# A change to a kernel

A Trainium2 kernel in raw Bass. Each change is traced through the code before it is run; then its result is given, and at the end why.

## The inputs

From the reference program:

~~~python
D_MODEL = 2048
BATCH = 1
SEQ = 256
DEPTH = 1
CHUNK = 64
N_MIXERS = 2
EPS = 1e-6
GLA_HEADS = 4
GLA_KEY_WIDTH = D_MODEL // 2
GLA_VAL_WIDTH = D_MODEL
GLA_DK = GLA_KEY_WIDTH // GLA_HEADS
GLA_DV = GLA_VAL_WIDTH // GLA_HEADS
GLA_GATE_RANK = 16
GLA_GATE_TEMP = 16.0
GLA_IN_WIDTH = 2 * GLA_KEY_WIDTH + 2 * GLA_VAL_WIDTH + GLA_GATE_RANK
S5_WIDTH = D_MODEL // 2
S5_GROUP = 16
S5_GROUPS = S5_WIDTH // S5_GROUP
S5_STATE = 64
S5_DT_MIN = 1e-3
S5_DT_MAX = 1e-1
S5_EIG_CLIP = -1e-4
MLP_HIDDEN = 4 * D_MODEL
D_MIX = D_MODEL
SB_WIDTH = D_MIX // 2
LRU_WIDTH = D_MIX - SB_WIDTH
SB_HEAD_DIM = 128
SB_HEADS = SB_WIDTH // SB_HEAD_DIM
LRU_BLOCKS = 8
LRU_BLOCK_DIM = LRU_WIDTH // LRU_BLOCKS
CONV_WIDTH = 4
LRU_C = 8.0
Q_BLOCK = 128
D_IN = 4 * SB_WIDTH + 2 * LRU_WIDTH
_drawn_inputs = setup_inputs
def setup_inputs(seed=0):
    out = dict(first_inputs(seed))
    for name, value in second_inputs(seed + 1).items():
        if name != "x":
            out[name + "_2"] = value
    return out
def setup_inputs(seed=0):
    import zlib
    import numpy as np
    out = dict(_drawn_inputs(seed))
    spreads = {}
    factors = {'gla_norm': 3.004,
     'gla_o_norm': 6.191,
     'mlp_norm': 3.675,
     'norm_gain_2': 3.952,
     'q_norm_gain_2': 8.0,
     'k_norm_gain_2': 8.0,
     'conv_b_2': 4.145,
     'lru_b_a_2': 64.0,
     'lru_b_x_2': 40.338}
    for name, (base, spread) in spreads.items():
        noise = np.random.default_rng([zlib.crc32(name.encode()), seed]).standard_normal(out[name].shape)
        drawn = base * np.exp(spread * noise) if base else spread * noise
        out[name] = __import__('jax').numpy.asarray(drawn.astype(out[name].dtype))
    for name, factor in factors.items():
        out[name] = (out[name] * factor).astype(out[name].dtype)
    return out
~~~

## The kernel

This version passes the check below. Parts that the changes do not touch are left out, as marked.

~~~python
import concourse.bass as bass
from concourse import mybir
from contextlib import ExitStack
F32 = mybir.dt.float32
F32R = mybir.dt.float32r
ALU = mybir.AluOpType
ACT = mybir.ActivationFunctionType
AX = mybir.AxisListType
P = 128
D = 2048
S = 256
TT = S // P
KT = D // P
N = 512
CK = 2
CH = KT // CK
RING = 4
EPS = 1e-6
CHUNK = 64
GH = 4
GDK = 256
RANK = 16
LOW = 32 + RANK
HD = 128
SH = 8
LRU_C = 8.0
CONV = 4
MLP_BLOCKS = 4
KINDS = "kkqq" + "vr" * GH + "oooo" + ("uuuu" + "dddd") * (MLP_BLOCKS - 1) + "uuuuDDDD" \
    + "xxKKQQVVggll" + "ffff"
PANELS = len(KINDS)
FIRST_O = KINDS.index("o")
FIRST_U = KINDS.index("u")
FIRST_DL = KINDS.index("D")
FIRST_X = KINDS.index("x")
FIRST_F = KINDS.index("f")
ST_X, ST_O, ST_MLP, ST_FIN, ST_N2, ST_KQ, ST_ALL = 0, 1, 5, 6, 7, 8, 12
ST_WIDTH = [TT] * ST_KQ + [TT * 4] * (ST_ALL - ST_KQ)
CONV_TAPS = ({5: (3, 2), 6: (1, 0)}, {5: (3,), 6: (2,), 12: (1,), 13: (0,)})
def count(kinds, p):
    return sum(k in kinds for k in KINDS[:p + 1])
def groups_before(turn):
    turned = sum(KINDS[q] in "qrouDxKQgl" for q in range(min(turn - 1, PANELS)))
    return CH + (4 if turn > 2 else 0) + 2 * turned
def turned(done):
    return done - CH if done <= groups_before(FIRST_U + 1) else done - CH - 2 * KINDS.count("u")
def first_bank(t):
    block = (t - FIRST_U) // 8
    in_mlp = FIRST_U <= t < FIRST_X
    if in_mlp and KINDS[t] == "u":
        return 4 * ((t + block + 1) % 2)
    return 2 * (t % 2) + (4 if in_mlp and block % 2 == 0 else 0)
def turn_bank(t, g):
    return g if t == FIRST_U else 4 + g
def gate_bank(i):
    return 6 + (i + 1) % 2 if i < 2 else 2 + i
def lru_step(t, c, j):
    return CH * (t - FIRST_X - 2 - j) + c - 8 * j
def gated_block_kernel(nc, weights, x, x_turned, columns, w_gate_low, w_gate_up, gla_b_gate, gla_o_norm,
                       final_norm, q_norm_gain_2, k_norm_gain_2, lru_w_a_2, lru_w_x_2, out):
    ctx = ExitStack()
    with ctx:
        def sb(name, shape, dt=F32):
            return ctx.enter_context(nc.sbuf_tensor(name, shape, dt))
        def sem(name):
            return ctx.enter_context(nc.semaphore(name))
        raw = sb("raw", [P, RING, CK, N])
        w_hi = sb("w_hi", [P, RING, CK, N], F32R)
        w_lo = sb("w_lo", [P, RING, CK, N], F32R)
        xa = sb("xa", [P, KT, 2, S], F32R)
        xb = sb("xb", [P, KT, 2, S], F32R)
        xa_hi, xa_lo = xa[:, :, 0, :], xa[:, :, 1, :]
        xb_hi, xb_lo = xb[:, :, 0, :], xb[:, :, 1, :]
        h = sb("h", [P, TT, D])
        stage = sb("stage", [P, 2, TT, N])
# ... lines 76 to 83 left out
        par = sb("par", [P, P])
        qk_gain = sb("qk_gain", [P, 4])
# ... lines 86 to 91 left out
        ARENA = 16384
# ... lines 93 to 97 left out
        def room(start, *dims):
            size = 1
            for n in dims:
                size *= n
            v = arena[:, start:start + size]
            if len(dims) == 2:
                v = v.rearrange("p (a b) -> p a b", b=dims[1])
            if len(dims) == 3:
                v = v.rearrange("p (a b c) -> p a b c", b=dims[1], c=dims[2])
            return v
# ... lines 108 to 134 left out
        PAD = CONV - 1
# ... lines 136 to 150 left out
        banks = ctx.enter_context(nc.psum_tensor("banks", [P, 8, N], F32))
        tp, aux = banks[:, 4:6, :], banks[:, 6:8, :]
        def acc(t, tt):
            return banks[:, first_bank(t) + tt, :]
        def acc_both(t):
            return banks[:, first_bank(t):first_bank(t) + TT, :]
        raw_in = [sem(f"raw_in{i}") for i in range(RING)]
        hi_ready, lo_ready = sem("hi_ready"), sem("lo_ready")
        chunk_used = sem("chunk_used")
        acc_read_act, acc_read_dve = sem("acc_read_act"), sem("acc_read_dve")
        stage_act, stage_dve = sem("stage_act"), sem("stage_dve")
        tp_ready = sem("tp_ready")
        tp_hi, tp_lo = sem("tp_hi"), sem("tp_lo")
        par_in = sem("par_in")
        xt_in = [sem(f"xt_in{i}") for i in range(CH)]
        x_in = [sem(f"x_in{i}") for i in range(TT)]
        first_in, first_hi, first_lo = sem("first_in"), sem("first_hi"), sem("first_lo")
        gain_in, up_in, wg_in = sem("gain_in"), sem("up_in"), sem("wg_in")
        bias_in = sem("bias_in")
        consts, pool_chain = sem("consts"), sem("pool_chain")
        ms_ready, rs_ready = sem("ms_ready"), sem("rs_ready")
        sq_ready = sem("sq_ready")
        act_chain, dve_chain = sem("act_chain"), sem("dve_chain")
        wg_hi, wg_lo = sem("wg_hi"), sem("wg_lo")
# ... lines 175 to 199 left out
        out_ready, half_done = sem("out_ready"), sem("half_done")
        out_sent = [sem(f"out_sent{i}") for i in range(2)]
        def stage_z(b):
            return stage[:, b, :, :].rearrange("p t (a s) -> p (t a) s", s=S)
        def stage_u(b, g):
            return stage_z(b)[:, 2 * g:2 * g + 2, :]
        def woven(w, slot, k):
            return w[:, slot, :, k * S:(k + 1) * S].rearrange("p a b -> p b a")
        def unwoven(m):
            return m.rearrange("p j (b a) -> p j a b", a=TT)
        def by_tile(m):
            return m.rearrange("p j (a b) -> p j a b", a=TT)
        x_v = x[0].rearrange("(t p) d -> p t d", p=P)
        out_v = out[0].rearrange("(t p) d -> p t d", p=P)
        x_t = room(0, KT, S)
        C_GLA, C_MLP, C_N2, C_CONV, C_LAM, C_BA, C_BX, C_CB = 0, 16, 48, 64, 96, 104, 112, 120
        R1S, R1H, R2, R2H, RF2, T0, T1, RM2 = 0, 2, 4, 6, 8, 10, 12, 14
        Q_X, Q_O, Q_M, Q_F, Q_N, Q_KQ = 0, 2, 10, 18, 26, 40
        L_SP, L_NEG, L_BA, L_BX, L_T = 0, 8, 16, 24, 32
        block = ctx.enter_context(nc.Block())
        @block.sync
        def _(sp):
            def load(n):
                if n >= RING:
                    sp.wait_ge(lo_ready, n - RING + 1)
                sp.dma_start(raw[:, n % RING, :, :], weights[n]).then_inc(raw_in[n % RING], 16)
            for k, arrived in ((0, first_in), (1, raw_in[0])):
                sp.dma_start(raw[:, 0, :, k * S:(k + 1) * S], weights[0, :, :, k * S:(k + 1) * S]).then_inc(arrived, 16)
            sp.dma_start(x_t[:, CK:2 * CK, :], x_turned[:, CK:2 * CK, :]).then_inc(xt_in[1], 16)
            for n in range(1, CH):
                load(n)
                if n + 1 < CH:
                    k = CK * (n + 1)
                    sp.dma_start(x_t[:, k:k + CK, :], x_turned[:, k:k + CK, :]).then_inc(xt_in[n + 1], 16)
                if n == RING - 1:
                    sp.dma_start(wg_raw, w_gate_low).then_inc(wg_in, 16)
            load(CH)
            for tt in range(TT):
                load(CH + 1 + tt)
                sp.dma_start(h[:, tt, :], x_v[:, tt, :]).then_inc(x_in[tt], 16)
            for n in range(CH + 1 + TT, CH * PANELS):
                load(n)
            sp.wait_ge(out_ready, 7)
            sp.dma_start(out_v[:, 0, 3 * N:4 * N], stage[:, 1, 0, :]).then_inc(out_sent[1], 16)
            for half in range(2):
                sp.wait_ge(out_ready, 8 + half)
                cols = slice(half * S, (half + 1) * S)
                sp.dma_start(out_v[:, 1, 3 * N:4 * N][:, cols], stage[:, 1, 1, cols]).then_inc(out_sent[1], 16)
            sp.wait_ge(out_sent[0], 16 * TT * 2)
            sp.wait_ge(out_sent[1], 16 * (2 * TT + 1))
        @block.gpsimd
        def _(pool):
            steps = [0]
            def link(ins):
                steps[0] += 1
                ins.then_inc(pool_chain, 1)
                pool.wait_ge(pool_chain, steps[0])
            def triangle(m, value, op, base=0):
                link(pool.memset(m, value))
                link(pool.affine_select(out=m, in_=m, compare_op=op, fill=0.0, base=base,
                                        pattern=[[-1, P]], channel_multiplier=1))
# ... lines 261 to 272 left out
            triangle(draft[:, 0, :], -1.0, ALU.is_ge)
            triangle(draft[:, 1, :], -2.0 ** 100, ALU.is_ge)
            pool.tensor_copy(ident_r[:, :], ident[:, :])
            pool.tensor_copy(below[:, :], draft[:, 0, :])
            pool.tensor_copy(neg_mask[:, :], draft[:, 1, :])
            pool.memset(neg_ones[:, :].bitcast(F32), -1.0).then_inc(consts, 1)
            pool.dma_start(qk_gain[:, 0:1], q_norm_gain_2[0].rearrange("(p a) -> p a", a=1)).then_inc(gain_in, 16)
            pool.dma_start(qk_gain[:, 1:2], k_norm_gain_2[0].rearrange("(p a) -> p a", a=1)).then_inc(gain_in, 16)
            pool.wait_ge(chunk_used, 3)
            pool.dma_start(w_up_gate[0:LOW, :], w_gate_up).then_inc(up_in, 16)
            pool.wait_ge(chunk_used, CH - 2)
            pool.dma_start(b_gate, gla_b_gate[0].partition_broadcast(P)).then_inc(bias_in, 16)
            pool.wait_ge(chunk_used, CH)
            pool.dma_start(o_gain[:, :], gla_o_norm[0].partition_broadcast(P)).then_inc(gain_in, 16)
            def power(i):
                pool.wait_ge(ms_ready, i + 1)
                w = ST_WIDTH[i]
                pool.tensor_tensor(rs[:, i, 0:w], ms[:, i, 0:w], neg_half[:, 0:w], ALU.pow)\
                    .then_inc(rs_ready, 1)
            pool.wait_ge(consts, 3)
            for i in range(ST_MLP):
                power(i)
            pool.wait_ge(chunk_used, CH * (FIRST_O + 1))
            pool.wait_ge(tp_lo, groups_before(FIRST_O + 1))
            pool.dma_start(fin_gain, final_norm.partition_broadcast(P)).then_inc(late_in, 16)
            pool.dma_start(lru_w[:, 0, :, :], lru_w_a_2[0].rearrange("g i j -> i g j")).then_inc(late_in, 16)
# ... lines 299 to 302 left out
        def _(pe):
            def operand(kind):
                return (xa_hi, xa_lo) if kind in "kqvruxKQVgl" else (xb_hi, xb_lo)
            def multiply(t, c):
                if c == 0:
                    if t == FIRST_U:
                        pe.wait_ge(o_read, GH)
                        pe.wait_ge(tp_lo, groups_before(t))
                    if t >= 2:
                        for s, kinds in ((acc_read_act, "kqvruxKQVgl"), (acc_read_dve, "kqvouDdxKQVf")):
                            pe.wait_ge(s, count(kinds, t - 2))
                first = KINDS[t] != KINDS[t - 1] and KINDS[t] in "oudDxf" or t == 0
                if first:
                    if t == 0:
                        pe.wait_ge(tp_lo, c + 1)
                    else:
                        src = {"o": FIRST_O - 8 + 1 + 2 * (c // 2), "u": FIRST_U - 4 + c // 2}
                        pe.wait_ge(tp_lo, groups_before(src.get(KINDS[t], t - 4 + c // 2) + 1) + c % 2 + 1)
                pe.wait_ge(lo_ready, CH * t + c + 1)
                if KINDS[t] == "u":
                    multiply_up(t, c).then_inc(chunk_used, 1)
                    return
                for k in range(CK):
                    for tt in range(TT):
                        last = multiply_tile(t, c, k, tt)
                last.then_inc(chunk_used, 1)
            def multiply_tile(t, c, k, tt):
                slot, kt = (CH * t + c) % RING, CK * c + k
                xh, xl = operand(KINDS[t])
                o = acc(t, tt)
                xs = slice(tt * P, (tt + 1) * P)
                pe.matmul(o, xh[:, kt, xs], woven(w_hi, slot, k), start=kt == 0, stop=False)
                pe.matmul(o, xh[:, kt, xs], woven(w_lo, slot, k), start=False, stop=False)
                return pe.matmul(o, xl[:, kt, xs], woven(w_hi, slot, k), start=False, stop=kt == KT - 1)
            def multiply_last():
                t, first = PANELS - 1, CH - 2
                for c in range(first, CH):
                    pe.wait_ge(lo_ready, CH * t + c + 1)
                    for k in range(CK):
                        last = multiply_tile(t, c, k, 0)
                last.then_inc(half_done, 1)
                for c in range(first, CH):
                    for k in range(CK):
                        last = multiply_tile(t, c, k, 1)
                    last.then_inc(chunk_used, 1)
            def multiply_up(t, c):
                slot, own = (CH * t + c) % RING, first_bank(t)
                for w, width in ((w_hi, 2 * S), (w_lo, S)):
                    for k in range(CK):
                        kt = CK * c + k
                        for j in range(N // P):
                            last = pe.matmul(banks[:, own + j, 0:width], w[:, slot, k, j * P:(j + 1) * P],
                                             xa[:, kt, 0:width // S, :].rearrange("p h (a b) -> p h b a", a=TT),
                                             start=w is w_hi and kt == 0, stop=w is w_lo and kt == KT - 1)
                return last
            def multiply_first():
                for kt, rounded, rest in ((0, first_hi, first_lo), (1, hi_ready, lo_ready)):
                    for xs, ws, ready, n in ((xa_hi, w_hi, rounded, 1), (xa_lo, w_hi, tp_lo, 1), (xa_hi, w_lo, rest, 1)):
                        if kt == 0 and ws is w_hi and xs is xa_hi:
                            pe.wait_ge(tp_hi, 1)
                        pe.wait_ge(ready, n)
                        for tt in range(TT):
                            last = pe.matmul(acc(0, tt), xs[:, kt, tt * P:(tt + 1) * P], woven(ws, 0, kt),
                                             start=kt == 0 and ws is w_hi and xs is xa_hi, stop=False)
                last.then_inc(chunk_used, 1)
            def multiply_next(c):
                pe.wait_ge(tp_hi, c + 1)
                pe.wait_ge(hi_ready, c + 1)
                for xs, ws in ((xa_hi, w_hi), (xa_lo, w_hi), (xa_hi, w_lo)):
                    if xs is xa_lo:
                        pe.wait_ge(tp_lo, c + 1)
                    if ws is w_lo:
                        pe.wait_ge(lo_ready, c + 1)
                    for k in range(CK):
                        kt = CK * c + k
                        for tt in range(TT):
                            last = pe.matmul(acc(0, tt), xs[:, kt, tt * P:(tt + 1) * P], woven(ws, c, k),
                                             start=False, stop=False)
                last.then_inc(chunk_used, 1)
            def group(bank, it_wait, src, swapped=0):
                if it_wait is not None:
                    pe.wait_ge(tp_hi, it_wait)
                    pe.wait_ge(tp_lo, it_wait)
                for k in range(2):
                    for tt in range(TT):
                        at = 2 * k + (tt ^ swapped)
                        last = pe.transpose(banks[:, bank, at * P:(at + 1) * P], src(k, tt), ident[:, :])
                last.then_inc(tp_ready, 1)
            def turn_panel(t):
                q = t - 1
# ... lines 393 to 400 left out
                    def src(k, tt):
                        f = 2 * g + k
                        if kind in "oD":
                            j = (q - KINDS.index(kind)) * 4 + f
                            return h[:, tt, j * P:(j + 1) * P]
                        return stage[:, q % 2, tt, f * P:(f + 1) * P]
                    group(turn_bank(t, g), groups_before(t) + g - 1, src, swapped=int(kind == "Q"))
            def gate_low():
                pe.wait_ge(wg_lo, 1)
                pe.wait_ge(tp_lo, CH)
                for kt in range(KT):
                    for i, xs in enumerate((xa_hi, xa_lo)):
                        last = pe.matmul(aux[0:LOW, 0, 0:S], gate_w[:, kt, :],
                                         xs[:, kt, :].rearrange("p (a b) -> p b a", a=TT),
                                         start=kt == 0 and i == 0, stop=kt == KT - 1 and i == 1)
                last.then_inc(low_ready, 1)
            def gate_up(i):
                tt, half = divmod(i, 2)
                if i == 0:
                    pe.wait_ge(low_out, 1)
                    pe.wait_ge(up_in, 16)
                pe.matmul(banks[:, gate_bank(i), :], g_low[0:LOW, tt * P:(tt + 1) * P],
                          w_up_gate[0:LOW, half * N:(half + 1) * N], start=True, stop=True)\
                    .then_inc(gate_ready, 1)
            def span_sums():
                pe.wait_ge(log_ready, 2)
                for k in range(8):
                    for tt in range(TT):
                        last = pe.matmul(aux[:, 0, k * 7:(k + 1) * 7], log_a[:, tt, k * P:(k + 1) * P],
                                         spans[:, tt, :], start=tt == 0, stop=tt == 1)
                last.then_inc(span_ready, 1)
            def suffix_sums(i):
                tt, half = divmod(i, 2)
                if i == 0:
                    pe.wait_ge(gate_out, 4)
                if i == 1:
                    pe.wait_ge(decay_ready, 1)
                if i >= 2:
                    pe.wait_ge(suf_out, i - 1)
                pe.matmul(aux[:, (i + 1) % 2, :], suffix[:, :], log_a[:, tt, half * N:(half + 1) * N],
                          start=True, stop=True).then_inc(suf_ready, 1)
            def turn_keys(g):
                g0 = groups_before(2)
                if g == 0:
                    pe.wait_ge(keys_ready, 2)
                group(4 + g % 2, g0 + g - 1, lambda k, tt: keys[:, tt, (2 * g + k) * P:(2 * g + k + 1) * P])
# ... lines 447 to 468 left out
            def gla_out(hd):
                pe.wait_ge(vals_act, hd + 1)
                pe.wait_ge(vals_dve, hd + 1)
                if hd == 0:
                    pe.wait_ge(sc_act, GH)
                    pe.wait_ge(sc_dve, GH)
                else:
                    pe.wait_ge(o_read, hd)
                pe.matmul(aux[:, 0, :], scores[:, hd, 0:P], vals[:, 0, :], start=True, stop=True)
                pe.matmul(aux[:, 1, :], scores[:, hd, P:2 * P], vals[:, 0, :], start=True, stop=False)
                pe.matmul(aux[:, 1, :], scores[:, hd, 2 * P:3 * P], vals[:, 1, :], start=False, stop=True)\
                    .then_inc(o_ready, 1)
            def lru_gates(b):
                pe.wait_ge(conv_ready, b // 4 + 1)
                if b >= 2:
                    pe.wait_ge(lru_th, b - 1)
                else:
                    pe.wait_ge(late_in, 48)
                for i in range(2):
                    last = pe.matmul(aux[:, b % 2, i * S:(i + 1) * S], lru_w[:, i, b, :],
                                     conv[:, b % 4, :], start=i == 0, stop=True, skip_group_check=True)
                last.then_inc(lru_mm, 1)
# ... lines 491 to 507 left out
            def sb_breaks(h0):
                pair = (h0, h0 + 1)
                for hd in pair:
                    pe.wait_ge(sp_out, hd + 1)
                    for part in (sp_hi, sp_lo):
                        pe.matmul(aux[:, hd % 2, 0:384], below[:, :], part[:, hd % 2, :], start=False, stop=False,
                                  skip_group_check=True)
                for hd in pair:
                    for part in (sp_hi, sp_lo):
                        last = pe.matmul(aux[:, hd % 2, 0:P], neg_ones[:, :], part[:, hd % 2, S:S + P], start=False,
                                         stop=part is sp_lo, skip_group_check=True)
                    last.then_inc(lw_ready, 1)
            def sb_values(h0):
                for hd in (h0, h0 + 1):
                    pe.wait_ge(w_out_s, hd + 1)
                    pe.wait_ge(v2_act, hd // 4 + 1)
                    pe.wait_ge(v2_dve, hd // 4 + 1)
                    b = aux[:, hd % 2, :]
                    w = wts[:, hd % 2, :]
                    v = slice(hd * P, (hd + 1) * P)
                    pe.matmul(b[:, 0:S], v2[:, 0, v], w[:, 0:S], start=True, stop=False, skip_group_check=True)
                    pe.matmul(b[:, 0:P], v2[:, 1, v], w[:, S:S + P], start=False, stop=True,
                              skip_group_check=True).then_inc(y_ready, 1)
# ... lines 531 to 584 left out
            def keep_running(n):
                for _ in range(n):
                    pe.transpose(aux[:, 0, 0:P], ident[:, :], ident[:, :])
# ... lines 588 to 591 left out
        def panel_done(eng, t):
            eng.wait_ge(chunk_used, CH * t)
        @block.scalar
        def _(act):
            steps = [0]
            def link(ins):
                steps[0] += 1
                ins.then_inc(act_chain, 1)
                act.wait_ge(act_chain, steps[0])
            def split_hi(t, c):
                n = CH * t + RING + c
                if n >= CH * PANELS:
                    return
                act.wait_ge(raw_in[n % RING], 16 * ((CH * t + RING + c) // RING + 1))
                act.wait_ge(chunk_used, CH * t + c + 1)
                act.activation(w_hi[:, n % RING, :, :], raw[:, n % RING, :, :], ACT.Copy)\
                    .then_inc(hi_ready, 1)
            def split_turned(g):
                act.wait_ge(xt_in[g], 16)
                for k in range(2 * g, 2 * g + 2):
                    ins = act.activation(xa_hi[:, k, :], x_t[:, k, :], ACT.Copy, scale=par[:, C_GLA + k:C_GLA + k + 1])
                ins.then_inc(tp_hi, 1)
            def split_x(bank, dst, k0, gain, wait):
                act.wait_ge(tp_ready, turned(wait))
                src = banks[:, bank, :].rearrange("p (a b) -> p a b", b=S)
                if gain is None:
                    act.activation(dst[:, k0:k0 + 2, :], src, ACT.Copy).then_inc(tp_hi, 1)
                    return
                for k in range(2):
                    ins = act.activation(dst[:, k0 + k, :], src[:, k, :], ACT.Copy,
                                         scale=par[:, gain + k0 + k:gain + k0 + k + 1])
                ins.then_inc(tp_hi, 1)
            def move_first(dst, done, scale=1.0):
                act.wait_ge(tp_ready, turned(done))
                act.activation(dst, tp[:, 0, :].rearrange("p (a b) -> p a b", b=S), ACT.Copy,
                               scale=scale).then_inc(tp_hi, 1)
                act.wait_ge(tp_hi, done)
                act.sem_inc(tp_hi, 1)
            def squares(src, tt, col, junk_to):
                act.activation(junk_to, src, ACT.Square, accum_out=sums[:, col:col + 1])\
                    .then_inc(sq_ready, 1)
                sq_count[0] += 1
                act.wait_ge(sq_ready, sq_count[0])
            sq_count = [0]
            def before(t, c):
# ... lines 637 to 724 left out
                if prev and prev in "qroDx" and c == (4 if prev == "D" or prev == "r" and t < FIRST_O else 3):
                    for g in range(2):
                        G = groups_before(t) + g + 1
# ... lines 728 to 818 left out
                for j in range(2):
                    step = lru_step(t, c, j)
                    if step == 3:
                        act.wait_ge(lru_th, 4 * j + 4)
                        for i in range(4):
# ... lines 824 to 827 left out
                            last = act.activation(lru_u[:, i, :], th_r[:, i, :], ACT.Tanh, bias=sp4, scale=sp4)
                        last.then_inc(lru_exp, 1)
                    if step == 5:
                        act.wait_ge(lru_sq, j + 1)
                        act.activation(lru_u, lru_u, ACT.Sqrt, scale=0.25).then_inc(lru_root, 1)
                if prev and prev in "KQ" and c == 1:
                    act.wait_ge(kq_sq, q - 50 + 1)
                    act.activation(sq2, stage[:, b, :, :], ACT.Square).then_inc(kq_red, 1)
                if 55 <= t <= 58:
                    if c == 1:
# ... lines 838 to 849 left out
                                .then_inc(w_out_s, 1)
            def run(t):
                for c in range(CH):
                    before(t, c)
                    if t < PANELS:
                        split_hi(t, c)
            act.dma_start(par[:, :], columns).then_inc(par_in, 16)
            act.dma_start(x_t[:, 0:CK, :], x_turned[:, 0:CK, :]).then_inc(xt_in[0], 16)
            act.wait_ge(pool_chain, 2)
            act.activation(sums[:, 79:80], ident[:, 0:1], ACT.Copy)
            act.wait_ge(par_in, 16)
            split_turned(0)
            for k, arrived, done in ((0, first_in, first_hi), (1, raw_in[0], hi_ready)):
                act.wait_ge(arrived, 16)
                own = slice(k * S, (k + 1) * S)
                act.activation(w_hi[:, 0, :, own], raw[:, 0, :, own], ACT.Copy).then_inc(done, 1)
            for n in range(1, RING):
                split_turned(n)
                act.wait_ge(raw_in[n], 16)
                act.activation(w_hi[:, n, :, :], raw[:, n, :, :], ACT.Copy).then_inc(hi_ready, 1)
            for t in range(PANELS + 1):
                run(t)
        @block.vector
        def _(dve):
            steps = [0]
            def link(ins):
                steps[0] += 1
                ins.then_inc(dve_chain, 1)
                dve.wait_ge(dve_chain, steps[0])
            def split_lo(t, c):
                n = CH * t + RING + c
                if n >= CH * PANELS:
                    return
                dve.wait_ge(hi_ready, CH * t + RING + c + 1)
                dve.tensor_tensor(w_lo[:, n % RING, :, :], raw[:, n % RING, :, :],
                                  w_hi[:, n % RING, :, :].bitcast(F32), ALU.subtract).then_inc(lo_ready, 1)
            def rest_turned(g):
                dve.wait_ge(tp_hi, g + 1)
                for k in range(2 * g, 2 * g + 2):
                    ins = dve.scalar_tensor_tensor(
                        out=xa_lo[:, k, :], in0=x_t[:, k, :], scalar=par[:, C_GLA + k:C_GLA + k + 1],
                        in1=xa_hi[:, k, :].bitcast(F32), op0=ALU.mult, op1=ALU.subtract)
                ins.then_inc(tp_lo, 1)
            def rest_x(bank, hi, lo, k0, gain, wait):
                dve.wait_ge(tp_hi, wait)
                src = banks[:, bank, :].rearrange("p (a b) -> p a b", b=S)
                if gain is None:
                    dve.tensor_tensor(lo[:, k0:k0 + 2, :], src, hi[:, k0:k0 + 2, :].bitcast(F32),
                                      ALU.subtract).then_inc(tp_lo, 1)
                    return
                for k in range(2):
                    ins = dve.scalar_tensor_tensor(
                        out=lo[:, k0 + k, :], in0=src[:, k, :],
                        scalar=par[:, gain + k0 + k:gain + k0 + k + 1],
                        in1=hi[:, k0 + k, :].bitcast(F32), op0=ALU.mult, op1=ALU.subtract)
                ins.then_inc(tp_lo, 1)
            def move_second(dst, done, scale=None):
                dve.wait_ge(tp_lo, done - 2)
                dve.sem_inc(tp_lo, 1)
                dve.wait_ge(tp_ready, turned(done))
                src = tp[:, 1, :].rearrange("p (a b) -> p a b", b=S)
                if scale is None:
                    dve.tensor_copy(dst, src).then_inc(tp_lo, 1)
                else:
                    dve.tensor_scalar(dst, src, scale, None, ALU.mult).then_inc(tp_lo, 1)
            def mean(i, src, width):
                dve.tensor_scalar(ms[:, i, 0:ST_WIDTH[i]], src, 1.0 / width, EPS, ALU.mult, ALU.add)\
                    .then_inc(ms_ready, 1)
            def half_panel(t, dst, scale):
                panel_done(dve, t)
                dve.tensor_scalar(dst, acc(t - 1, 1), scale, None, ALU.mult)\
                    .then_inc(acc_read_dve, 1)
                dve.wait_ge(acc_read_dve, count("kqvouDdxKQVf", t - 1))
# ... lines 923 to 937 left out
            def before(t, c):
# ... lines 939 to 941 left out
                if c == 0 and t:
# ... lines 943 to 972 left out
                    if prev and prev in "odD":
# ... lines 974 to 983 left out
                        else:
                            for tt in range(TT):
                                last = dve.scalar_tensor_tensor(
                                    out=hj[:, tt, :], in0=acc(q, tt), scalar=scl[:, RM2 + tt:RM2 + tt + 1],
                                    in1=hj[:, tt, :], op0=ALU.mult, op1=ALU.add)
                            last.then_inc(h_added, 1)
                        dve.wait_ge(h_added, count("odD", t - 1))
                        dve.sem_inc(acc_read_dve, 1)
# ... lines 992 to 1014 left out
                    if prev and prev in "gl":
                        dve.wait_ge(silu_act, count("rgl", q))
                        dve.scalar_tensor_tensor(out=stage[:, b, :, :], in0=stage[:, b, :, :], scalar=1.0,
                                                 in1=zt2, op0=ALU.add, op1=ALU.mult).then_inc(stage_dve, 1)
                    if prev == "f":
                        j = q - FIRST_F
                        if j >= 2:
                            dve.wait_ge(out_sent[j % 2], 16 * TT)
                        whole, left, right = slice(0, N), slice(0, S), slice(S, N)
                        if t < PANELS:
                            panel_done(dve, t)
                        else:
                            dve.wait_ge(half_done, 1)
                        for tt, cols in ((0, whole), (1, whole)) if t < PANELS else ((0, whole), (1, left), (1, right)):
                            if t == PANELS and tt == 1:
                                panel_done(dve, t)
                            dve.scalar_tensor_tensor(
                                out=stage[:, b, tt, cols], in0=h[:, tt, j * N:(j + 1) * N][:, cols],
                                scalar=rs[:, ST_FIN, tt:tt + 1], in1=acc(q, tt)[:, cols],
                                op0=ALU.mult, op1=ALU.add).then_inc(out_ready, 1)
                        if t < PANELS:
                            dve.wait_ge(out_ready, TT * (j + 1))
                            dve.sem_inc(acc_read_dve, 1)
                if prev == "D" and c == 1:
                    j = q - FIRST_DL
                    if j == 0:
# ... lines 1041 to 1045 left out
                if prev == "u" and c == 2:
                    for g in range(2):
                        k = 4 * ((q - FIRST_U) % 4) + 2 * g
                        dve.wait_ge(tp_hi, groups_before(t) + g + 1)
                        dve.tensor_tensor(xb_lo[:, k:k + 2, :], stage_u(b, g),
                                          xb_hi[:, k:k + 2, :].bitcast(F32), ALU.subtract).then_inc(tp_lo, 1)
                if prev and prev in "qroDx" and c == (4 if prev == "D" or prev == "r" and t < FIRST_O else 3):
                    for g in range(2):
                        G = groups_before(t) + g + 1
# ... lines 1055 to 1226 left out
                for j in range(2):
# ... lines 1228 to 1237 left out
                    if step == 7:
                        dve.wait_ge(lru_root, j + 1)
                        link(dve.tensor_tensor(th_i, lru_u, th_i, ALU.mult))
                        for i in range(4):
                            ins = dve.tensor_tensor_scan(lru_h[:, 4 * j + i, :], lru_a[:, i, :],
                                                         th_i[:, i, :], 0.0, ALU.mult, ALU.add)
                        ins.then_inc(lru_done, 1)
                if prev and prev in "KQ":
                    i = q - 50
# ... lines 1247 to 1257 left out
                if 55 <= t <= 58:
                    if c in (1, 2):
# ... lines 1260 to 1266 left out
                        dve.tensor_tensor(sp_lo[:, i, :], soft_sp[:, i, :], sp_hi[:, i, :].bitcast(F32),
                                          ALU.subtract).then_inc(sp_out, 1)
                    if c == 6:
                        for hd in (2 * (t - 55), 2 * (t - 55) + 1):
                            dve.wait_ge(y_ready, hd + 1)
                            dve.tensor_copy(y_t[:, hd, P:S], aux[:, hd % 2, 0:P])
                            dve.tensor_copy(y_t[:, hd, 0:P], aux[:, hd % 2, P:S]).then_inc(y_out, 1)
            def run(t):
                for c in range(CH):
                    before(t, c)
                    if t < PANELS:
                        split_lo(t, c)
            dve.wait_ge(par_in, 16)
            rest_turned(0)
            for k, rounded, done in ((0, first_hi, first_lo), (1, hi_ready, lo_ready)):
                dve.wait_ge(rounded, 1)
                own = slice(k * S, (k + 1) * S)
                dve.tensor_tensor(w_lo[:, 0, :, own], raw[:, 0, :, own], w_hi[:, 0, :, own].bitcast(F32),
                                  ALU.subtract).then_inc(done, 1)
            for n in range(1, RING):
                rest_turned(n)
                dve.wait_ge(hi_ready, n + 1)
                dve.tensor_tensor(w_lo[:, n, :, :], raw[:, n, :, :], w_hi[:, n, :, :].bitcast(F32),
                                  ALU.subtract).then_inc(lo_ready, 1)
            for t in range(PANELS + 1):
                run(t)
_OUT = (1, S, D)
def lay_out(a):
    import numpy as np
    def panels(w, first, count):
        k, n = w.shape[0] // D, count * N
        w = w[:, first:first + n].reshape(k, CH, CK, P, count, N)
        return w.transpose(0, 4, 1, 3, 2, 5).reshape(-1, P, CK, N)
    def woven(w, first, count):
        chunks = panels(w, first, count)
        return chunks.reshape(-1, P, CK, N // 2, 2).transpose(0, 1, 4, 2, 3).reshape(-1, P, 2, CK * N // 2)
    gla_in, in_2 = a["gla_w_in"][0], a["w_in_2"][0]
    keys_at, vals_at, gates_at = GH * GDK, 2 * GH * GDK, 2 * GH * GDK + D
    parts = [woven(gla_in, keys_at, 2), woven(gla_in, 0, 2)]
    for j in range(GH):
        parts += [woven(gla_in, vals_at + j * N, 1), woven(gla_in, gates_at + j * N, 1)]
    parts.append(woven(a["gla_w_out"][0], 0, 4))
    for b in range(MLP_BLOCKS):
        parts.append(panels(a["mlp_w_up"][0], b * D, 4))
        parts.append(woven(a["mlp_w_down"][0][b * D:(b + 1) * D], 0, 4))
    parts += [woven(in_2, first, 2) for first in (4096, 1024, 0, 2048, 3072, 5120)]
    parts.append(woven(a["w_out_2"][0], 0, 4))
    columns = np.concatenate([np.reshape(a[name], (-1, P)) for name in (
        "gla_norm", "mlp_norm", "final_norm", "norm_gain_2", "conv_w_2", "lru_lambda_2", "lru_b_a_2",
        "lru_b_x_2", "conv_b_2")]).T
    w_low = gla_in[:, gates_at + D:].reshape(KT, P, RANK).transpose(1, 0, 2)
    w_up = np.zeros((LOW, GH * GDK), np.float32)
    w_up[0:RANK] = w_up[LOW - RANK:] = a["gla_w_gate_up"][0]
    x_turned = a["x"][0].T.reshape(KT, P, S).transpose(1, 0, 2)
    return dict(weights=np.concatenate(parts), x=a["x"], x_turned=x_turned, columns=columns, w_gate_low=w_low,
                w_gate_up=w_up, **{name: a[name] for name in (
                    "gla_b_gate", "gla_o_norm", "final_norm", "q_norm_gain_2", "k_norm_gain_2", "lru_w_a_2",
                    "lru_w_x_2")})
def kernel(**inputs):
    import numpy as np
    import concourse.bacc as bacc
# ... lines 1328 to 1331 left out
    for name, a in laid.items():
        a = np.ascontiguousarray(a)
        arrays[f"in_{name}"] = a
        args.append(nc.dram_tensor(f"in_{name}", a.shape, F32, kind="ExternalInput").ap())
    out = nc.dram_tensor("result", _OUT, F32, kind="ExternalOutput").ap()
# ... lines 1337 to 1339 left out
~~~

## The check

Each version is built for the chip and then run in the instruction-level simulator with its race detector on. The run must end, and the outputs must be finite and agree with the reference within bounds. A version can fail by a data race, a semaphore race, a deadlock, NaN or inf, wrong values, a read of memory that it has not written, or a refusal by the build. The simulator fills memory that was never written with NaN and refuses most reads of bytes that still belong to an earlier tile.

## Change 1, to the kernel above

~~~diff
--- before.py
+++ after.py
@@ -165,6 +165,7 @@
         xt_in = [sem(f"xt_in{i}") for i in range(CH)]
         x_in = [sem(f"x_in{i}") for i in range(TT)]
         first_in, first_hi, first_lo = sem("first_in"), sem("first_hi"), sem("first_lo")
+        x0_in, x0_hi, x0_lo = sem("x0_in"), sem("x0_hi"), sem("x0_lo")
         gain_in, up_in, wg_in = sem("gain_in"), sem("up_in"), sem("wg_in")
         bias_in = sem("bias_in")
         consts, pool_chain = sem("consts"), sem("pool_chain")
@@ -203,6 +204,8 @@
             return stage[:, b, :, :].rearrange("p t (a s) -> p (t a) s", s=S)
         def stage_u(b, g):
             return stage_z(b)[:, 2 * g:2 * g + 2, :]
+        def woven_first(w, k):
+            return w[:, 0, k, :].rearrange("p (a b) -> p b a", a=2)
         def woven(w, slot, k):
             return w[:, slot, :, k * S:(k + 1) * S].rearrange("p a b -> p b a")
         def unwoven(m):
@@ -223,8 +226,9 @@
                 if n >= RING:
                     sp.wait_ge(lo_ready, n - RING + 1)
                 sp.dma_start(raw[:, n % RING, :, :], weights[n]).then_inc(raw_in[n % RING], 16)
-            for k, arrived in ((0, first_in), (1, raw_in[0])):
-                sp.dma_start(raw[:, 0, :, k * S:(k + 1) * S], weights[0, :, :, k * S:(k + 1) * S]).then_inc(arrived, 16)
+            sp.dma_start(raw[:, 0, 0, :], weights[0, :, 0, :]).then_inc(first_in, 16)
+            sp.dma_start(par[:, :], columns).then_inc(par_in, 16)
+            sp.dma_start(raw[:, 0, 1, :], weights[0, :, 1, :]).then_inc(raw_in[0], 16)
             sp.dma_start(x_t[:, CK:2 * CK, :], x_turned[:, CK:2 * CK, :]).then_inc(xt_in[1], 16)
             for n in range(1, CH):
                 load(n)
@@ -276,13 +280,13 @@
             pool.tensor_copy(below[:, :], draft[:, 0, :])
             pool.tensor_copy(neg_mask[:, :], draft[:, 1, :])
             pool.memset(neg_ones[:, :].bitcast(F32), -1.0).then_inc(consts, 1)
-            pool.dma_start(qk_gain[:, 0:1], q_norm_gain_2[0].rearrange("(p a) -> p a", a=1)).then_inc(gain_in, 16)
-            pool.dma_start(qk_gain[:, 1:2], k_norm_gain_2[0].rearrange("(p a) -> p a", a=1)).then_inc(gain_in, 16)
             pool.wait_ge(chunk_used, 3)
             pool.dma_start(w_up_gate[0:LOW, :], w_gate_up).then_inc(up_in, 16)
             pool.wait_ge(chunk_used, CH - 2)
             pool.dma_start(b_gate, gla_b_gate[0].partition_broadcast(P)).then_inc(bias_in, 16)
             pool.wait_ge(chunk_used, CH)
+            pool.dma_start(qk_gain[:, 0:1], q_norm_gain_2[0].rearrange("(p a) -> p a", a=1)).then_inc(gain_in, 16)
+            pool.dma_start(qk_gain[:, 1:2], k_norm_gain_2[0].rearrange("(p a) -> p a", a=1)).then_inc(gain_in, 16)
             pool.dma_start(o_gain[:, :], gla_o_norm[0].partition_broadcast(P)).then_inc(gain_in, 16)
             def power(i):
                 pool.wait_ge(ms_ready, i + 1)
@@ -333,7 +337,8 @@
                 xs = slice(tt * P, (tt + 1) * P)
                 pe.matmul(o, xh[:, kt, xs], woven(w_hi, slot, k), start=kt == 0, stop=False)
                 pe.matmul(o, xh[:, kt, xs], woven(w_lo, slot, k), start=False, stop=False)
-                return pe.matmul(o, xl[:, kt, xs], woven(w_hi, slot, k), start=False, stop=kt == KT - 1)
+                whole = t == PANELS - 1 and tt == 1 and c == CH - 3 and k == CK - 1
+                return pe.matmul(o, xl[:, kt, xs], woven(w_hi, slot, k), start=False, stop=kt == KT - 1 or whole)
             def multiply_last():
                 t, first = PANELS - 1, CH - 2
                 for c in range(first, CH):
@@ -341,10 +346,21 @@
                     for k in range(CK):
                         last = multiply_tile(t, c, k, 0)
                 last.then_inc(half_done, 1)
-                for c in range(first, CH):
-                    for k in range(CK):
-                        last = multiply_tile(t, c, k, 1)
-                    last.then_inc(chunk_used, 1)
+                for half in range(2):
+                    o = acc(t, 1)[:, half * S:(half + 1) * S]
+                    for c in range(first, CH):
+                        slot = (CH * t + c) % RING
+                        for k in range(CK):
+                            kt = CK * c + k
+                            own = slice(k * S + half * P, k * S + (half + 1) * P)
+                            for xs, w in ((xb_hi, w_hi), (xb_hi, w_lo), (xb_lo, w_hi)):
+                                last = pe.matmul(o, xs[:, kt, P:S], w[:, slot, :, own].rearrange("p a b -> p b a"),
+                                                 start=False, stop=kt == KT - 1 and xs is xb_lo,
+                                                 skip_group_check=True)
+                        if half:
+                            last.then_inc(chunk_used, 1)
+                    if not half:
+                        last.then_inc(half_done, 1)
             def multiply_up(t, c):
                 slot, own = (CH * t + c) % RING, first_bank(t)
                 for w, width in ((w_hi, 2 * S), (w_lo, S)):
@@ -356,14 +372,16 @@
                                              start=w is w_hi and kt == 0, stop=w is w_lo and kt == KT - 1)
                 return last
             def multiply_first():
-                for kt, rounded, rest in ((0, first_hi, first_lo), (1, hi_ready, lo_ready)):
-                    for xs, ws, ready, n in ((xa_hi, w_hi, rounded, 1), (xa_lo, w_hi, tp_lo, 1), (xa_hi, w_lo, rest, 1)):
-                        if kt == 0 and ws is w_hi and xs is xa_hi:
-                            pe.wait_ge(tp_hi, 1)
-                        pe.wait_ge(ready, n)
-                        for tt in range(TT):
-                            last = pe.matmul(acc(0, tt), xs[:, kt, tt * P:(tt + 1) * P], woven(ws, 0, kt),
-                                             start=kt == 0 and ws is w_hi and xs is xa_hi, stop=False)
+                pe.wait_ge(first_hi, 1)
+                for kt, xs, ws, ready in ((0, xa_hi, w_hi, x0_hi), (0, xa_hi, w_lo, first_lo), (0, xa_lo, w_hi, x0_lo),
+                                          (1, xa_hi, w_hi, hi_ready), (1, xa_lo, w_hi, tp_lo),
+                                          (1, xa_hi, w_lo, lo_ready)):
+                    pe.wait_ge(ready, 1)
+                    if kt == 1 and ready is hi_ready:
+                        pe.wait_ge(tp_hi, 1)
+                    for tt in range(TT):
+                        last = pe.matmul(acc(0, tt), xs[:, kt, tt * P:(tt + 1) * P], woven_first(ws, kt),
+                                         start=kt == 0 and ws is w_hi and xs is xa_hi, stop=False)
                 last.then_inc(chunk_used, 1)
             def multiply_next(c):
                 pe.wait_ge(tp_hi, c + 1)
@@ -853,16 +871,19 @@
                     before(t, c)
                     if t < PANELS:
                         split_hi(t, c)
-            act.dma_start(par[:, :], columns).then_inc(par_in, 16)
-            act.dma_start(x_t[:, 0:CK, :], x_turned[:, 0:CK, :]).then_inc(xt_in[0], 16)
+            act.dma_start(x_t[:, 0, :], x_turned[:, 0, :]).then_inc(x0_in, 16)
+            act.dma_start(x_t[:, 1, :], x_turned[:, 1, :]).then_inc(xt_in[0], 16)
             act.wait_ge(pool_chain, 2)
             act.activation(sums[:, 79:80], ident[:, 0:1], ACT.Copy)
+            act.wait_ge(first_in, 16)
+            act.activation(w_hi[:, 0, 0, :], raw[:, 0, 0, :], ACT.Copy).then_inc(first_hi, 1)
             act.wait_ge(par_in, 16)
-            split_turned(0)
-            for k, arrived, done in ((0, first_in, first_hi), (1, raw_in[0], hi_ready)):
+            for k, arrived, done in ((0, x0_in, x0_hi), (1, xt_in[0], tp_hi)):
                 act.wait_ge(arrived, 16)
-                own = slice(k * S, (k + 1) * S)
-                act.activation(w_hi[:, 0, :, own], raw[:, 0, :, own], ACT.Copy).then_inc(done, 1)
+                act.activation(xa_hi[:, k, :], x_t[:, k, :], ACT.Copy, scale=par[:, C_GLA + k:C_GLA + k + 1])\
+                    .then_inc(done, 1)
+            act.wait_ge(raw_in[0], 16)
+            act.activation(w_hi[:, 0, 1, :], raw[:, 0, 1, :], ACT.Copy).then_inc(hi_ready, 1)
             for n in range(1, RING):
                 split_turned(n)
                 act.wait_ge(raw_in[n], 16)
@@ -1026,7 +1047,9 @@
                         else:
                             dve.wait_ge(half_done, 1)
                         for tt, cols in ((0, whole), (1, whole)) if t < PANELS else ((0, whole), (1, left), (1, right)):
-                            if t == PANELS and tt == 1:
+                            if t == PANELS and cols is left:
+                                dve.wait_ge(half_done, 2)
+                            if t == PANELS and cols is right:
                                 panel_done(dve, t)
                             dve.scalar_tensor_tensor(
                                 out=stage[:, b, tt, cols], in0=h[:, tt, j * N:(j + 1) * N][:, cols],
@@ -1276,13 +1299,22 @@
                     before(t, c)
                     if t < PANELS:
                         split_lo(t, c)
+            def rest_weights(k, done):
+                dve.tensor_tensor(w_lo[:, 0, k, :], raw[:, 0, k, :], w_hi[:, 0, k, :].bitcast(F32), ALU.subtract)\
+                    .then_inc(done, 1)
+            def rest_x0(k, done):
+                dve.scalar_tensor_tensor(
+                    out=xa_lo[:, k, :], in0=x_t[:, k, :], scalar=par[:, C_GLA + k:C_GLA + k + 1],
+                    in1=xa_hi[:, k, :].bitcast(F32), op0=ALU.mult, op1=ALU.subtract).then_inc(done, 1)
+            dve.wait_ge(first_hi, 1)
+            rest_weights(0, first_lo)
             dve.wait_ge(par_in, 16)
-            rest_turned(0)
-            for k, rounded, done in ((0, first_hi, first_lo), (1, hi_ready, lo_ready)):
-                dve.wait_ge(rounded, 1)
-                own = slice(k * S, (k + 1) * S)
-                dve.tensor_tensor(w_lo[:, 0, :, own], raw[:, 0, :, own], w_hi[:, 0, :, own].bitcast(F32),
-                                  ALU.subtract).then_inc(done, 1)
+            dve.wait_ge(x0_hi, 1)
+            rest_x0(0, x0_lo)
+            dve.wait_ge(tp_hi, 1)
+            rest_x0(1, tp_lo)
+            dve.wait_ge(hi_ready, 1)
+            rest_weights(1, lo_ready)
             for n in range(1, RING):
                 rest_turned(n)
                 dve.wait_ge(hi_ready, n + 1)
@@ -1311,6 +1343,8 @@
         parts.append(woven(a["mlp_w_down"][0][b * D:(b + 1) * D], 0, 4))
     parts += [woven(in_2, first, 2) for first in (4096, 1024, 0, 2048, 3072, 5120)]
     parts.append(woven(a["w_out_2"][0], 0, 4))
+    weights = np.concatenate(parts)
+    weights[0] = weights[0].reshape(P, 2, CK, N // 2).transpose(0, 2, 1, 3).reshape(P, CK, N)
     columns = np.concatenate([np.reshape(a[name], (-1, P)) for name in (
         "gla_norm", "mlp_norm", "final_norm", "norm_gain_2", "conv_w_2", "lru_lambda_2", "lru_b_a_2",
         "lru_b_x_2", "conv_b_2")]).T
@@ -1318,7 +1352,7 @@
     w_up = np.zeros((LOW, GH * GDK), np.float32)
     w_up[0:RANK] = w_up[LOW - RANK:] = a["gla_w_gate_up"][0]
     x_turned = a["x"][0].T.reshape(KT, P, S).transpose(1, 0, 2)
-    return dict(weights=np.concatenate(parts), x=a["x"], x_turned=x_turned, columns=columns, w_gate_low=w_low,
+    return dict(weights=weights, x=a["x"], x_turned=x_turned, columns=columns, w_gate_low=w_low,
                 w_gate_up=w_up, **{name: a[name] for name in (
                     "gla_b_gate", "gla_o_norm", "final_norm", "q_norm_gain_2", "k_norm_gain_2", "lru_w_a_2",
                     "lru_w_x_2")})
~~~

### Trace

1. The diff, hunk by hunk.
 - Semaphores `x0_in, x0_hi, x0_lo` are added.
 - `woven_first(w, k)` is added: a view of slot 0, row `k`.
 - SP loads chunk 0 as two rows (`first_in`, `raw_in[0]`), with the `par` load between them (`par_in`).
 - Pool issues the two `qk_gain` loads (`gain_in`) after `chunk_used >= CH`.
 - `multiply_tile` gets the `whole` stop.
 - `multiply_last` computes token tile 1 in two column halves of one bank and increments `half_done` a second time.
 - `multiply_first` is reordered with new waits.
 - The ACT prologue splits x rows 0 and 1 and weight rows 0 and 1 separately.
 - The DVE tail waits `half_done` 2 before `left` and `panel_done` before `right`.
 - The DVE prologue gets `rest_weights` and `rest_x0`.
 - `lay_out` re-lays `weights[0]`.

2. Layout of chunk 0. `woven` in `lay_out` makes each chunk [P, parity 2, CK*256]. The new line reshapes chunk 0 to (P, 2, CK, 256), transposes to (P, CK, 2, 256) and flattens to [P, CK, 512]. Row `k` then holds parity 0 for 256 columns, then parity 1. `w[:, 0, k, :].rearrange("p (a b) -> p b a", a=2)` yields column 2b+a, which is what `woven(w, 0, k)` gave with the old layout. Is chunk 0 read by the old view anywhere? `multiply_next(c)` uses `woven(ws, c, k)`; the printed prologue puts chunks 1 to 3 in slots 1 to 3, and chunk 4 reaches slot 0 with the old layout. The calling line is in the omitted part, but chunk 0 belongs to `multiply_first`. The layouts agree.

3. Chunk 0 on SP. `raw_in[0]` gets 16 from row 1 and 32 after chunk 4. `split_hi(0, 0)` has n = 4 and waits 16 * (4 // 4 + 1) = 32, so the count is unchanged. Row 0 has its own semaphore `first_in`, waited at 16 by ACT. Reload of slot 0 waits `lo_ready >= 1`, which `rest_weights(1, lo_ready)` gives after `rest_weights(0, first_lo)` on the same strict FIFO engine. ACT's reads of raw precede through `first_hi` and `hi_ready`, both waited by DVE. This is closed.

4. `par` on SP. ACT waits `par_in` 16 before its first `scale=par[...]`, and DVE waits it before `rest_x0(0, ...)`. One DMA increments it, 16 in all. No wait lies in front of the issue on SP. There is no fault.

5. Prologue chains, by hand.
 - ACT: `first_in` 16, row 0 of w_hi, `first_hi` = 1; `x0_in` 16, xa_hi row 0, `x0_hi` = 1; `xt_in[0]` 16, xa_hi row 1, `tp_hi` = 1; `raw_in[0]` 16, `hi_ready` = 1.
 - DVE: `first_hi`, `first_lo` = 1; `x0_hi`, `x0_lo` = 1; `tp_hi`, `tp_lo` = 1; `hi_ready`, `lo_ready` = 1.
 - PE waits `first_hi` and `x0_hi`, then `first_lo`, `x0_lo`, `hi_ready` with `tp_hi`, `tp_lo`, `lo_ready`, each for 1.

 ACT waits on no DVE semaphore here, so no cycle forms. Each operand's writer is behind a wait: xa_lo row 0 by `x0_lo`, w_lo row 1 by `lo_ready`. `split_turned(1)` then brings `tp_hi` to 2, and `rest_turned(1)` waits 2, so the counts keep step. Only the first hi-by-hi product of kt 0 has `start` true, one per token tile, and the two tiles are in different banks.

6. `gain_in`. The total stays 48. All three loads now lie behind `chunk_used >= 8`. Would a reader of `qk_gain` wait at 32, or during panel 0? The waiting lines are left out; nothing printed waits on `gain_in`. The point stays undecided and is not used.

7. Values in `multiply_last`. For half 0, `own` is k*256 to k*256+128, both parities, giving 256 columns; half 1 takes the next 128. The pattern `p b a` gives output columns 0 to 255, then 256 to 511. The stationary operand `xs[:, kt, P:S]` is tile 1. All six products per chunk are present and `start=False`, so they add onto chunks 0 to 5, whose bits were set by kt 0. Closing the group early with `whole` has no effect on the bits: the Trainium skill's PSUM page says `last_mm` behaves as 0x0. The sums are right.

8. Counts at the tail. `half_done` goes to 1 after tile 0 and to 2 after half 0 of tile 1. `chunk_used` gets its last two increments in half 1. The last `split_hi` needs `chunk_used` of CH*PANELS - 4, met earlier, so no hang follows. `out_ready` goes 7, 8, 9, matching SP's waits of 7 and 8 + half.

9. Bank use at the tail. The PE order is half 0 into `acc(t, 1)[:, 0:256]`, `half_done` = 2, then at once twelve matmuls of half 1 into `acc(t, 1)[:, 256:512]`. `acc(t, tt)` is `banks[:, first_bank(t) + tt, :]`, and one bank holds 512 fp32, so both halves lie in one bank across all four quadrants. DVE now does `dve.wait_ge(half_done, 2)` and reads `acc(q, tt)[:, cols]` with `cols` = 0:256 and tt = 1. Is anything between that read and the half-1 writes? PE has no wait in the second trip of `for half in range(2)`, and DVE's `panel_done(dve, t)` now stands only before `right`. Nothing orders them.

10. Do disjoint columns save it? The Trainium skill's PSUM page says that a TensorE write and a VectorE read of one bank and quadrant at once raise `PSUM_COLLISION`, whether they touch the same bytes or disjoint columns, and that the reader mostly gets wrong data. Before the change both `left` and `right` waited `panel_done`, after the last matmul; tile 0's read overlapped tile 1's matmuls, but tile 1 has the next bank. So the removed wait before `left` was the one that kept the bank single-user.

11. Could timing keep them apart? After tile 0, DVE reads the 512 columns of tile 0 while half 0 runs; then it meets `half_done` 2. Half 0 is twelve matmuls of 256 columns, about 110 ns each when warm, some 1.3 µs in all. DVE's 512-column fp32 PSUM read takes around 0.7 µs. The `left` read thus starts about when half 1 starts, and half 1 runs for another 1.3 µs. The overlap is expected on the ordinary schedule.

12. Weighing. The prologue, the layout and the counts hold on the printed lines; the `gain_in` readers are unseen. The fault met is DVE's `left` read of the bank that PE is still writing for half 1, unordered in both directions. A PSUM bank conflict in the last panel is the forecast.

Verdict before the run: it fails with a data race (chance of passing: 22 in 100).

### Result

The version failed with a data race.

~~~text
PsumBankConflict: PSUM bank conflict (core 0): DVE READ(banks) and the earlier PE WRITE(banks) both use PSUM bank 3, partitions 0-31, and nothing orders them: the earlier instruction is PE instruction #7090 and engine DVE is only synchronized with PE instructions through #7078.
Prior Instruction I-9230 :  PE Matmult out=[dt.float32@banks_set+1792:[[4096, 128], [1, 256]]] in=[dt.float32r@w_hi_set+3456:[[4096, 128], [1, 128], [512, 2]], dt.float32r@xb_set+8064:[[8192, 128], [1, 128]]] start_tensor_calc=False stop_tensor_calc=True tile_size=(128, 128) tile_position=(0, 0)  update:S[chunk_used]++1
Current Instruction I-13254 : DVE TensorScalarPtr wait:S[half_done]>=2 out=[dt.float32@stage_set+1536:[[2048, 128], [1, 256]]] in=[dt.float32@h_set+3584:[[4096, 128], [1, 256]], dt.float32@rs_set+49:[[96, 128], [1, 1]], dt.float32@banks_set+1536:[[4096, 128], [1, 256]]] op0=AluOpType.mult reverse0=False op1=AluOpType.add reverse1=False apply_transpose=False is_tensor_scalar_addr=False is_scalar_tensor_tensor=True is_tensor_tensor_scan=False negate_second_output=False  update:S[out_ready]++1
~~~

## Trying a fix

Step 9 found this: DVE's left read at banks offset 1536, released by half_done>=2 (through #7078), meets PE #7090, the twelfth half-1 matmul, at offset 1792 in bank 3. The early wait is the faulty line; left needs panel_done, as before.

~~~diff
--- before.py
+++ after.py
@@ -1049,5 +1049,5 @@
                         for tt, cols in ((0, whole), (1, whole)) if t < PANELS else ((0, whole), (1, left), (1, right)):
                             if t == PANELS and cols is left:
-                                dve.wait_ge(half_done, 2)
+                                panel_done(dve, t)
                             if t == PANELS and cols is right:
                                 panel_done(dve, t)
~~~

With panel_done before left, DVE waits for the last chunk_used increment, on #7090, so bank 3 has no PE write left; tile 0 is still read early, from bank 2. The second half_done increment follows the counted first one on PE, so it is no semaphore race. The wait before right becomes redundant. The remaining risk is a fault hidden behind this one, such as wrong values from the re-laid chunk 0 or the split sums, and it looks small. Chance of passing: 94 in 100.

The patched version passed the check.

The pass confirms that, with `left` behind `panel_done`, the order is complete in the simulator; the patched version was not run on a chip. The patch cures the fault but gives up the read of `left` during half 1, so the column split on PE and the second `half_done` increment serve no printed wait. Another place is PE: waiting for `out_ready` 8 before half 1 would also order the two, but half 1 would then not run during the read either; this was not run. No run tested the prologue, layout or `gain_in` hunks alone.

## Why change 1 failed

The deciding rule, in the message and the Trainium skill's PSUM page, goes by bank and quadrant, so disjoint columns do not help. In the kernel before the change, `panel_done` stood before both reads of tile 1, after PE's last write of the bank. A run on a chip would be harmed whenever the two overlap: it would end with an error status, and the read would mostly get wrong data.

The trace in hindsight. The forecast was right. Step 9 decided it: no wait between the halves on PE, and `panel_done` only before `right`. Step 10 supplied the rule that disjoint columns do not help. Step 11's overlap is an estimate of timing, not run; the checker needed only the missing order. Steps 2 and 6 rested partly on left-out lines (the callers of `multiply_next` and `multiply_first`, the readers of `qk_gain`). The patched version keeps the prologue, the chunk 0 layout and the moved `gain_in` loads as the change wrote them, so its pass shows that none of them fails this check; the left-out lines themselves stay unseen.

To carry over. When a last PSUM tile is split by columns so that the vector engine can read one part early, check that the part still being accumulated lies in another bank (or another quadrant), or that a wait orders the read against the remaining writes, since disjoint columns of one bank and quadrant still conflict.
